# A change to a kernel

A Trainium2 kernel in Tile for eight cores. Each change is traced through the code before it is run; then its result is given, and at the end why.

## The inputs

From the reference program:

~~~python
D_MODEL = 1024
BATCH = 1
SEQ = 256
DEPTH = 2
HEAD_DIM = 64
H_A = 4
H_B = 4
H_C = 8
D_MIX = (H_A + H_B + H_C) * HEAD_DIM
IDX_HEADS = 8
IDX_DIM = 64
TOPK_MAX = 256
DILATIONS = ((128, 1), (512, 4), (2048, 16))
Q_BLOCK = 128
D_FF = 2816
N_MOD = 9
IN_COLS = 3 * D_MIX + IDX_HEADS * IDX_DIM + IDX_DIM + IDX_HEADS
EPS = 1e-6
kernel_name = 'hybrid_dsa_stickbreak_dilated_macaron_adaln'
_drawn_inputs = setup_float32
def setup_float32(seed: int = 0) -> dict:
    key = jax.random.key(0)
    ks = jax.random.split(key, 24)
    f32 = jnp.float32
    L, D = DEPTH, D_MODEL
    def nrm(k, shape, scale):
        return jax.random.normal(k, shape, f32) * scale
    def gain(k, shape):
        return 1.0 + 0.05 * jax.random.normal(k, shape, f32)
    return {
        'x': nrm(ks[0], (BATCH, SEQ, D), 1.0),
        'c': nrm(ks[1], (BATCH, D), 1.0),
        'w_ada': nrm(ks[2], (L, D, N_MOD * D), 0.5 * D ** -0.5),
        'b_ada': nrm(ks[3], (L, N_MOD * D), 0.02),
        'norm_ffn1': gain(ks[4], (L, D)),
        'w_gate1': nrm(ks[5], (L, D, D_FF), D ** -0.5),
        'w_up1': nrm(ks[6], (L, D, D_FF), D ** -0.5),
        'w_down1': nrm(ks[7], (L, D_FF, D), D_FF ** -0.5),
        'norm_mix': gain(ks[8], (L, D)),
        'w_in': nrm(ks[9], (L, D, IN_COLS), D ** -0.5),
        'qn_a': gain(ks[10], (L, HEAD_DIM)),
        'kn_a': gain(ks[11], (L, HEAD_DIM)),
        'qn_c': gain(ks[12], (L, HEAD_DIM)),
        'kn_c': gain(ks[13], (L, HEAD_DIM)),
        'g_out': gain(ks[14], (L, D_MIX)),
        'w_out': nrm(ks[15], (L, D_MIX, D), D_MIX ** -0.5),
        'norm_ffn2': gain(ks[16], (L, D)),
        'w_gate2': nrm(ks[17], (L, D, D_FF), D ** -0.5),
        'w_up2': nrm(ks[18], (L, D, D_FF), D ** -0.5),
        'w_down2': nrm(ks[19], (L, D_FF, D), D_FF ** -0.5),
    }
def setup_float32(seed=0):
    import zlib
    import numpy as np
    out = dict(_drawn_inputs(seed))
    spreads = {}
    factors = {'norm_ffn1': 3.479,
     'qn_a': 6.543,
     'kn_a': 7.548,
     'qn_c': 5.5,
     'kn_c': 6.939,
     'norm_ffn2': 4.286}
    for name, (base, spread) in spreads.items():
        noise = np.random.default_rng([zlib.crc32(name.encode()), seed]).standard_normal(out[name].shape)
        drawn = base * np.exp(spread * noise) if base else spread * noise
        out[name] = jnp.asarray(drawn.astype(out[name].dtype))
    for name, factor in factors.items():
        out[name] = (out[name] * factor).astype(out[name].dtype)
    return out
def setup_inputs():
    return {k: jnp.asarray(v).astype(jnp.bfloat16) for k, v in setup_float32(0).items()}
~~~

## The kernel

This version passes the check below. Parts that the changes do not touch are left out, as marked.

~~~python
import contextlib
import numpy as np
import concourse.bass as bass
from concourse import mybir
BF = mybir.dt.bfloat16
H16 = mybir.dt.float16
F32 = mybir.dt.float32
I32 = mybir.dt.int32
ALU = mybir.AluOpType
ACT = mybir.ActivationFunctionType
AX = mybir.AxisListType
GROUPS = [list(range(8))]
# ... lines 13 to 33 left out
def _consts():
# ... lines 35 to 42 left out
    c["ident16"] = np.eye(128, dtype=np.float16)
# ... lines 44 to 78 left out
def _body(tc, ins, out):
    nc = tc.nc
    cn = {k: nc.inline_tensor(v, name="c_" + k) for k, v in _consts().items()}
    with contextlib.ExitStack() as es:
# ... lines 83 to 85 left out
        def mm_tile(shape, dt=F32, name="mm"):
            return ps.tile(shape, dt, name=name, tag="mm", bufs=6)
        def sm_tile(shape, dt=F32, name="sm"):
            return ps.tile(shape, dt, name=name, tag="sm", bufs=2)
        def tmp(shape, dt, name, bufs=1):
            return rot.tile(shape, dt, name=name, tag=name, bufs=bufs)
        def mm(*a, **k):
            return nc.tensor.matmul(*a, **k)
# ... lines 94 to 96 left out
        def start(dst, src, after=None):
            i = nc.sync.dma_start(out=dst, in_=src)
# ... lines 99 to 103 left out
        def dma(dst, src):
            todo.append((dst, src))
        def issue(n=None, after=None):
            n = len(todo) if n is None else n
            for dst, src in todo[:n]:
                start(dst, src, after)
            del todo[:n]
        rows = pool.tile([64, 128], BF, name="rows")
        nc.vector.memset(rows[:], 0.0)
        ada = {0: pool.tile([128, 9216], BF, name="ada0"), 1: None}
        def load_ada(l, m0, m1):
            dma(ada[l][:, m0 * 1024:m1 * 1024], ins["w_ada"][l][:, m0 * 1024:m1 * 1024])
        def load_const(name, shape, src, dt):
            t = pool.tile(shape, dt, name=name)
            dma(t[:], src)
            return t
        crow = pool.tile([1, 128], BF, name="crow")
        nc.sync.dma_start(out=crow[:], in_=ins["c"][:, :])
        scr = pool.tile([128, 1], F32, name="scr")
        scr2 = pool.tile([128, 1], F32, name="scr2")
        nc.vector.memset(scr[:], 0.0)
        one = pool.tile([1, 1], BF, name="one")
        nc.vector.memset(one[:], 1.0)
        def table(fn):
            nc.scalar.activation(scr2[:], scr[:], fn)
        table(ACT.Silu)
        for m in (0, 1):
            load_ada(0, m, m + 1)
        issue()
        for i, n in enumerate(("norm_ffn1", "norm_mix", "norm_ffn2")):
            nc.scalar.dma_start(out=rows[18 + 2 * i:20 + 2 * i, :], in_=ins[n][:, :])
        ident16 = pool.tile([128, 128], H16, name="ident16")
        identb = pool.tile([128, 128], BF, name="identb")
        identf = pool.tile([128, 128], F32, name="identf")
        nc.sync.dma_start(out=ident16[:], in_=cn["ident16"][:, :])
        x0 = pool.tile([128, 2, 128], BF, name="x0")
        dma(x0[:], ins["x"][0].rearrange("(h p) f -> p h f", p=128))
        bada = ins["b_ada"].rearrange("l (m c) -> (l m) c", c=1024)
        pidp = nc.gpsimd.partition_id()
        nc.gpsimd.dma_start(out=rows[0:18, :], in_=bada[:, bass.ds(pidp * 128, 128)])
        pc_ = sm_tile([128, 1], name="pcond")
        mm(pc_[:], lhsT=crow[:], rhs=one[:], start=True, stop=True)
        cond = pool.tile([128, 1], H16, name="cond")
        nc.scalar.activation(cond[:], pc_[:], ACT.Silu)
        nc.vector.tensor_copy(identb[:], ident16[:])
# ... lines 149 to 165 left out
        def load_in(l, part):
            w = ins["w_in"][l]
            ti, th = win[l]
            if part == 0:
                s = w[:, 768:1352].rearrange("(j p) f -> p j f", p=128)
                for a in range(4):
                    dma(ti[:, 2 * a:2 * a + 2, 0:512], s[:, 2 * a:2 * a + 2, 0:512])
            else:
                dma(ti[:, :, 576:648], w[:, 1280:1352].rearrange("(j p) f -> p j f", p=128))
                dma(ti[:, :, 512:576], w[:, bass.ds(hd * 64 + 1608, 64)].rearrange("(j p) f -> p j f", p=128))
                for dst, off, idx in ((0, 0, hd), (64, 2120, pid), (128, 256, hd), (192, 2632, pid),
                                      (256, 512, hd), (320, 1864, hd), (384, 3144, pid), (448, 1352, hd)):
                    dma(th[:, :, dst:dst + 64], w[:, bass.ds(idx * 64 + off, 64)].rearrange("(j p) f -> p j f", p=128))
# ... lines 179 to 184 left out
        gu, wd, win, wo = {}, {}, {}, {}
        gu[0, 1] = load_gu(0, 1)
        issue(3)
        pid = nc.partition_id()
        hf = pid % 2
# ... lines 190 to 192 left out
        win[0] = alloc_in(0)
# ... lines 194 to 198 left out
        phalf = pool.tile([128, 8], F32, name="phalf")
        nc.vector.memset(phalf[:], -0.5)
# ... lines 201 to 205 left out
        def warm(n):
            t = mm_tile([128, 512], name="warm")
            for i in range(n):
                mm(t[:], lhsT=ident16[:], rhs=wz[:], start=True, stop=True)
        def exchange(dst, src, stream, **kw):
            with tc.collective(replica_groups=GROUPS, shared_outs=[dst], sems=1, stream=stream) as cc:
                (recv,) = cc.sems
                inc = cc.remote_dma_broadcast_einops(dst, src, remote_sem=recv, **kw)
                cc.wait_inc(recv, inc, acquire=[dst])
        def gather(dst, src, stream):
            exchange(dst, src, stream, repeat="R p f -> S p R f")
        def a2a(dst, src, stream):
            exchange(dst, src, stream, rearrange="R p S f -> S p R f")
# ... lines 219 to 222 left out
        def mods_send(l, ms, name):
            nm = len(ms)
            p = sm_tile([128, nm, 8], name="pm" + name)
            for i, m in enumerate(ms):
# ... lines 227 to 229 left out
            ms_ = pool.tile([128, 8, nm], F32, name="ms" + name)
            nc.scalar.copy(ms_[:], p[:].rearrange("p m b -> p b m"))
# ... lines 232 to 234 left out
        def mods_recv(l, mr, nm, name, spans):
            red = pool.tile([128, nm], F32, name="red" + name)
            first = nc.vector.tensor_reduce(out=red[:], in_=mr[:].rearrange("p r m -> p m r"), axis=AX.X, op=ALU.add)
# ... lines 238 to 242 left out
        def gain_cols(l, s0, s1):
            nc.vector.scalar_tensor_tensor(out=gain[l][:, s0:s1], in0=md[l][:, 3 * s0 + 1:3 * s1 - 1:3], scalar=1.0,
                                           in1=colt[:, 18 + 2 * s0 + l:17 + 2 * s1 + l:2], op0=ALU.add, op1=ALU.mult)
# ... lines 246 to 248 left out
        issue(2, mods_mm[-1])
# ... lines 250 to 265 left out
        nc.vector.tensor_copy(identf[:], ident16[:])
        pay0 = [col_pay() for _ in range(2)]
        def x_first(l, s, h):
# ... lines 269 to 271 left out
            nc.vector.tensor_scalar(out=pay[:, 0:128], in0=xT[h][:], scalar1=gain[l][:, s:s + 1], scalar2=None, op0=ALU.mult)
            nc.vector.tensor_copy(pay[:, 128:130], md[l][:, 3 * s:3 * s + 1].to_broadcast([128, 2]))
            return pay, sq
        def x_send(ctx, h, rcv):
            pay, sq = ctx
            st = sm_tile([128, 1], name="st")
            mm(st[:], lhsT=sq[:], rhs=cst[:], start=True, stop=True)
            x = nc.vector.tensor_scalar(out=pay[:, 130:132].bitcast(F32), in0=st[:], scalar1=EPS / 8, scalar2=None, op0=ALU.add)
            gather(rcv[:, h].bitcast(I32), pay[:].bitcast(I32), "AB"[h])
            return x
        sh = {}
        def shift_cols(l):
            p = pool.tile([128, 2], H16, name=f"shp{l}")
            nc.vector.tensor_copy(p[:], md[l][:, 3:4].to_broadcast([128, 2]))
            sh[l] = pool.tile([128, 8, 2], H16, name=f"sh{l}")
            gather(sh[l][:].bitcast(I32), p[:].bitcast(I32), "M")
        def new_rcv(l, s):
# ... lines 289 to 295 stand in the diff
            rb = [None, None]
            def r_first(h):
                ms = tmp([128, 1], F32, "msf", 2)
                nc.vector.tensor_reduce(out=ms[:], in_=rcv[:, h, :, 130:132].bitcast(F32).rearrange("p k c -> p c k"), axis=AX.X, op=ALU.add)
                rc = tmp([128, 1], F32, "rcf", 2)
                nc.gpsimd.tensor_tensor(out=rc[:], in0=ms[:], in1=phalf[:, 0:1], op=ALU.pow)
                return rc
            pend = []
            def block(h, b, rc=None, mid=None):
                o, n = MB[b]
                p = mm_tile([128, 2, 129], name="pgu")
                first = None
                for q, w in enumerate((wg, wu)):
                    if q and mid:
                        mid()
                    for j in range(8):
                        x = mm(p[0:n, q, :], lhsT=w[:, j, o:o + n], rhs=rcv[:, h, j, 0:129], start=(j == 0), stop=(j == 7))
                        first = first or x
                if rc is not None:
                    rp = sm_tile([128, 128], name="rp")
                    mm(rp[:], lhsT=rc[:].to_broadcast([128, 128]), rhs=identf[:], start=True, stop=True)
                    rb[h] = tmp([128, 128], F32, "rbf", 2)
                    nc.scalar.copy(rb[h][:], rp[:])
# ... lines 319 to 323 left out
                nc.scalar.activation(sg[0:n, :], t1[0:n, 0, :], ACT.Silu, bias=bc[0:n, 0:1])
                nc.vector.tensor_mul(t1[0:n, 1, :], p[0:n, 1, 0:128], rb[h][0:n, :])
                flush()
                def fin_():
                    nc.vector.scalar_tensor_tensor(out=hid[h][0:n, b, :], in0=t1[0:n, 1, :], scalar=bc[0:n, 1:2],
                                                   in1=sg[0:n, :], op0=ALU.add, op1=ALU.mult)
                pend.append(fin_)
                return first
            def flush():
                if pend:
                    pend.pop()()
            def down(h):
                flush()
                snd = tmp([128, 8, 128], H16, "snd", 2)
                p = [mm_tile([128, 2, 128], name="pd") for _ in range(4)]
                for b, (o, n) in enumerate(MB):
                    for r in range(8):
                        mm(p[r // 2][:, r % 2, :], lhsT=d[0:n, b, r * 128:(r + 1) * 128], rhs=hid[h][0:n, b, :],
# ... lines 342 to 349 stand in the diff
            def finish(h, rs):
                if nxt is None:
                    def last():
                        po = mm_tile([128, 128], name="po")
                        mm(po[:], lhsT=xT[h][:], rhs=identf[:], start=True, stop=False)
                        for k in range(8):
                            mm(po[:], lhsT=rs[:, k, :], rhs=dgate[:], start=False, stop=(k == 7))
                        xo = tmp([128, 128], BF, "xo", 2)
                        nc.vector.tensor_copy(xo[:], po[:])
                        gather(fin[:, h], xo[:], "AB"[h])
                        nc.sync.dma_start(out=out[0, h * 128:(h + 1) * 128, :], in_=fin[:, h].rearrange("p r f -> p (r f)"))
                    return last, lambda: None
                nl, ns, nr = nxt
                box = []
                def a():
                    acc = mm_tile([128, 128], name="acc")
                    for k in range(8):
                        mm(acc[:], lhsT=ident16[:], rhs=rs[:, k, :], start=(k == 0), stop=(k == 7))
                    residual(acc[:], l, s, h)
                    box.append(x_first(nl, ns, h))
                def b():
                    return x_send(box[0], h, nr)
                return a, b
            rc = r_first(0)
            issue(loads[0], block(0, 0, rc))
            prev[0]()
            block(0, 1, None, lambda: issue(loads[1], prev[1]()))
            block(0, 2)
            if nxt is None:
                dgate = tmp([128, 128], H16, "dgate")
                nc.vector.tensor_scalar(out=dgate[:], in0=ident16[:], scalar1=gates[l][:, s:s + 1], scalar2=None, op0=ALU.mult)
            if pre:
                pre[0]()
            fA = finish(0, down(0))
            rc = r_first(1)
            post = hook() if hook else None
            block(1, 0, rc)
# ... lines 387 to 391 left out
            if pre:
                pre[1]()
            return finish(1, down(1))
        def bias_cols(l, blocks, name):
            nb = len(blocks)
            pb = mm_tile([128, nb], name="pb")
# ... lines 398 to 401 left out
            bc = tmp([128, nb], F32, "bc" + name)
            for i, (w, o, n) in enumerate(blocks):
                if i == 0 or n < 128:
                    k = sum(x[2] == n for x in blocks)
                    nc.scalar.copy(bc[0:n, i:i + k], pb[0:n, i:i + k])
            bd = tmp([128, nb, 128], H16, "bd" + name)
            for i, (w, o, n) in enumerate(blocks):
                nc.vector.tensor_scalar(out=bd[0:n, i, :], in0=ident16[0:n, :], scalar1=bc[0:n, i:i + 1], scalar2=None, op0=ALU.mult)
            return bd
        def bias_row(l, parts):
            br = tmp([1, 200], H16, "brow")
            p = mm_tile([1, 200], name="pbr")
            d0 = 0
            for i, (w, o, n) in enumerate(parts):
                for j in range(8):
                    mm(p[:, d0:d0 + n], lhsT=sh[l][:, j, 0:1], rhs=w[:, j, o:o + n],
                       start=(j == 0 and i == 0), stop=(j == 7), skip_group_check=True)
                d0 += n
            nc.scalar.copy(br[:, 0:d0], p[:, 0:d0])
            return br
# ... lines 422 to 431 stand in the diff
            rib = tmp([128, 256], H16, "rib")
            rbq = tmp([128, 256], F32, "rbq")
            rib_q = rib[:, bass.ds(hf * 128, 128)]
            hs = (slice(0, 128), slice(128, 256))
            def own(j):
                return rm[:, bass.ds(hf, 1), j, 0:128].rearrange("p o t -> p (o t)")
            def stats(h):
# ... lines 439 to 445 stand in the diff
                nc.vector.tensor_mul(rinv[h][:], ms[h][:], rc[h][:])
            def spread(h):
                rp = sm_tile([128, 256], name="rp2")
                mm(rp[:, 128:256], lhsT=rinv[h][:].to_broadcast([128, 128]), rhs=identf[:], start=True, stop=False, skip_group_check=True)
                mm(rp[:, 0:128], lhsT=rc[h][:].to_broadcast([128, 128]), rhs=identf[:], start=False, stop=True, skip_group_check=True)
                nc.scalar.copy(rib[:, hs[h]], rp[:, 128:256])
                nc.scalar.copy(rbq[:, hs[h]], rp[:, 0:128])
            def proj_kk(h):
                for j in range(8):
                    x = mm(pkk[h][:], lhsT=ti[:, j, 512:640], rhs=rm[:, h, j, 0:128], start=(j == 0), stop=False, skip_group_check=True)
                    if h == 1 and j == 0:
                        issue(loads, x)
            def proj_qk(h, qs=(0, 1)):
                for q in qs:
                    for j in range(8):
                        mm(pqk[:, q, hs[h]], lhsT=th[:, j, q * 128:q * 128 + 128], rhs=rm[:, h, j, 0:128],
                           start=(h == 0 and q == 0 and j == 0), stop=False, skip_group_check=True)
            def proj_v(h):
                for j in range(8):
                    mm(pv[:, h, :], lhsT=rm[:, h, j, 0:128], rhs=th[:, j, 256:448], start=(h == 0 and j == 0), stop=False, skip_group_check=True)
            def rank1(dst, lhsT, rhs):
                mm(dst, lhsT=lhsT, rhs=rhs, start=False, stop=True, skip_group_check=True)
            KK = tmp([128, 256], H16, "KK")
            ki2 = tmp([128, 256], H16, "ki2")
            QK = tmp([128, 2, 256], H16, "QK")
            Q1, K1 = QK[:, 0, :], QK[:, 1, :]
            V = tmp([128, 2, 192], H16, "V")
            def evac_kk(h):
                nc.vector.tensor_mul(KK[:, hs[h]], pkk[h][:], rbq[:, hs[h]])
                nc.vector.tensor_mul(ki2[0:64, hs[h]], pkk[h][64:128, :], rbq[64:128, hs[h]])
            def evac_v(h):
                nc.scalar.mul(V[:, h, :], pv[:, h, :], rc[h][:])
            def norm0(h):
                sqk = tmp([128, 2, 128], F32, "sqk", 2)
                nc.scalar.activation(sqk[:], pqk[:, :, hs[h]], ACT.Square)
                return sqk
            def norm1(h, sqk):
                pn = sm_tile([128, 4], name="pn")
                for q in range(2):
                    mm(pn[:, 2 * q:2 * q + 2], lhsT=sqk[:, q, :], rhs=blk[:], start=True, stop=True)
# ... lines 486 to 492 stand in the diff
                nc.scalar.copy(nk2[:], nr[:].unsqueeze(2).to_broadcast([128, 4, 64]))
                pnb = sm_tile([128, 2, 128], name="pnb")
# ... lines 495 to 519 stand in the diff
                rank1(pqk[:, q, hs[0]], bd[:, q, :], rib[:, hs[0]])
            sqA = norm0(0)
            pv = mm_tile([128, 2, 192], name="pv")
# ... lines 523 to 529 stand in the diff
            pqi = [mm_tile([128, 2, 128], name="pqi") for _ in range(2)]
            def proj_qi(b):
                for j in range(8):
                    mm(pqi[b // 2][:, b % 2, :], lhsT=ti[:, j, b * 128:b * 128 + 128], rhs=own(j), start=(b % 2 == 0 and j == 0), stop=False, skip_group_check=True)
            def bias_qi(b):
                rank1(pqi[b // 2][:, b % 2, :], bi[:, b, :], rib_q)
            proj_qi(0)
            proj_qi(1)
            pwi = sm_tile([128, 8], name="pwi")
            for j in range(8):
                mm(pwi[:], lhsT=own(j), rhs=ti[:, j, 640:648], start=(j == 0), stop=False)
# ... lines 541 to 564 stand in the diff
                for g in range(2):
                    for q in range(2):
                        ksrc = (ki2 if q == 0 else KK)[64 * q:64 * q + 64, :]
# ... lines 568 to 574 stand in the diff
            mm(pqb[0:64, :], lhsT=bd[0:64, 3, 0:64], rhs=rib[0:64, bass.ds(hf * 128, 128)], start=False, stop=True)
            psc = sm_tile([128, 256], name="psc")
            for i, h in enumerate((0, 2, 1, 3, 4, 6, 5, 7)):
# ... lines 578 to 586 stand in the diff
                wk = S
                for it in range(8):
                    m8 = tmp([128, 8], F32, "m8", 2)
                    nc.vector.max(out=m8[:], in_=wk[:])
                    yield m8
                    if it < 7:
                        nwk = tmp([128, 256], F32, "wk", 2)
                        nc.vector.match_replace(out=nwk[:], in_to_replace=m8[:], in_values=wk[:], imm_value=-3.0e38)
                        wk = nwk
                        yield None
            tk = topk()
            def step(n):
                r = None
                for _ in range(n):
                    r = next(tk)
                return r
            proj_qk(1)
# ... lines 604 to 624 stand in the diff
            ab = tmp([128, 256], H16, "ab")
            nc.gpsimd.tensor_tensor(out=ab[:, ::-1], in0=pp[:, 0:256], in1=pp[:, 1:257], op=ALU.subtract)
            post = hook() if hook else None
            pl = mm_tile([128, 384], name="pl")
            for i in range(2):
                mm(pl[:], lhsT=ident16[:], rhs=biasc[:, i, :], start=(i == 0), stop=False, skip_group_check=True)
            pa = mm_tile([128, 256], name="pa")
            for i in range(2):
# ... lines 633 to 639 stand in the diff
            sto = tmp([128, 4], F32, "sto")
            pbt = mm_tile([128, 2, 128], H16, name="pbt")
            for b in range(2):
                nc.tensor.transpose(pbt[:, b, :], ab[:, b * 128:(b + 1) * 128], ident16[:])
            ptb = tmp([128, 2, 128], H16, "ptb")
            nc.scalar.copy(ptb[:], pbt[:])
            pob = mm_tile([128, 192], name="pob")
            for b in range(2):
                mm(pob[64:128, 0:128], lhsT=V[:, b, 64:128], rhs=ptb[:, b, :], start=(b == 0), stop=(b == 1))
            pobq = sm_tile([128, 64], name="pobq")
            for b in range(2):
                mm(pobq[:], lhsT=ptb[:, b, :], rhs=V[:, b, 64:128], start=(b == 0), stop=(b == 1))
            nc.scalar.mul(pay[64:128, 0:128], pob[64:128, 0:128], gcol[64:128, l:l + 1])
            nc.scalar.activation(sqo[:], pobq[:], ACT.Square, scale=1.0 / 16, accum_out=sto[:, 2:3])
# ... lines 654 to 664 stand in the diff
            pc = tmp([128, 384], H16, "pc")
            dg = tmp([128, 2, 128], H16, "dg")
            QB = ((0, 128), (128, 256))
            for q, (o, n) in enumerate(QB):
# ... lines 669 to 679 stand in the diff
                mm(pct[:, 1 + b, :], lhsT=pc[:, 128 + b * 128:256 + b * 128], rhs=dg[:, 1, :], start=True, stop=True)
            warm(1)
            ptc = tmp([128, 3, 128], H16, "ptc")
            nc.scalar.copy(ptc[:], pct[:])
            poc = mm_tile([64, 256], name="poc")
            mm(poc[:, 0:128], lhsT=V[:, 0, 128:192], rhs=ptc[:, 0, :], start=True, stop=True)
            for b in range(2):
                mm(poc[:, 128:256], lhsT=V[:, b, 128:192], rhs=ptc[:, 1 + b, :], start=(b == 0), stop=(b == 1))
            pocq = sm_tile([128, 2, 64], name="pocq")
            mm(pocq[:, 0, :], lhsT=ptc[:, 0, :], rhs=V[:, 0, 128:192], start=True, stop=True)
            for b in range(2):
                mm(pocq[:, 1, :], lhsT=ptc[:, 1 + b, :], rhs=V[:, b, 128:192], start=(b == 0), stop=(b == 1))
            mb = tmp([128, 256], F32, "mb")
            nc.vector.tensor_scalar(out=mb[:], in0=S[:], scalar1=m8[:, 7:8], scalar2=NEG, op0=ALU.is_lt, op1=ALU.mult)
            la2 = tmp([128, 256], F32, "la2")
            nc.vector.tensor_tensor_reduce(out=la2[:], in0=pa[:], in1=mb[:], scale=-1.0, scalar=3.0e38, op0=ALU.add, op1=ALU.min, accum_out=mx[:, 2:3])
            pac = tmp([128, 256], H16, "pac")
            nc.scalar.activation(pac[:], la2[:], ACT.Exp, bias=mx[:, 2:3], scale=-1.0, accum_out=lsum[:, 2:3])
            nc.vector.tensor_scalar(out=pay[0:64, 0:256], in0=poc[:], scalar1=gcol[0:64, l:l + 1], scalar2=None, op0=ALU.mult)
            nc.vector.reciprocal(rls[:, 2:3], lsum[:, 2:3])
            for h in range(2):
                nc.scalar.activation(sqo[:], pocq[:, h, :], ACT.Square, scale=512.0 ** -0.5, accum_out=sto[:, h:h + 1])
            pat = [mm_tile([128, 128], H16, name="pat") for _ in range(2)]
            for b in range(2):
                nc.tensor.transpose(pat[b][:], pac[:, b * 128:(b + 1) * 128], ident16[:])
            rlb = sm_tile([128, 64], name="rlb")
            for t in range(2):
# ... lines 707 to 713 stand in the diff
                                           in1=hmask[:], op0=ALU.add, op1=ALU.mult)
            oc = pool.tile([128, 8, 264], H16, name=f"oc{l}", tag="oc")
            gather(oc[:].bitcast(I32), pay[:].bitcast(I32), "A")
            rlbs = tmp([128, 64], F32, "rlbs")
            nc.scalar.copy(rlbs[:], rlb[:])
            poaq = sm_tile([128, 64], name="poaq")
            for b in range(2):
                mm(poaq[:], lhsT=pta[b][:], rhs=V[:, b, 0:64], start=(b == 0), stop=(b == 1))
            poa = mm_tile([128, 64], name="poa")
            for t in range(2):
                for b in range(2):
                    mm(poa[64 * t:64 * t + 64, :], lhsT=V[:, b, 0:64], rhs=pta[b][:, 64 * t:64 * t + 64], start=(b == 0), stop=(b == 1))
            pay2 = tmp([128, 68], H16, "pay2")
            nc.scalar.activation(sqo[:], poaq[:], ACT.Square, scale=rls[:, 3:4], accum_out=sto[:, 3:4])
            nc.vector.scalar_tensor_tensor(out=pay2[:, 0:64], in0=poa[:], scalar=gcol[:, 2 + l:3 + l], in1=rlbs[:], op0=ALU.mult, op1=ALU.mult)
            nc.vector.scalar_tensor_tensor(out=pay2[:, 64:68].bitcast(F32), in0=sto[:, 3:4].to_broadcast([128, 2]), scalar=EPS / 4,
# ... lines 730 to 739 stand in the diff
            pyc = [mm_tile([128, 128], name="pyc") for _ in range(2)]
# ... lines 741 to 747 stand in the diff
                    if k % 2 == 0:
                        mm(pyb[h][:], lhsT=oc[64:128, k + h, 0:128], rhs=wo[l][64:128, 4 + k // 2, :], start=(k == 0), stop=(k == 6))
            def heads_a(h):
                for kk in range(4):
                    for t in range(2):
                        w = wo[l][0:64, 8 + kk, :] if t == 0 else wo[l][64:128, kk, :]
                        x = mm(pya[h][64 * t:64 * t + 64, :], lhsT=od[64 * t:64 * t + 64, 2 * kk + h, 0:64], rhs=w, start=(kk == 0), stop=(kk == 3))
                return x
            def scale_cb(h):
                nc.scalar.mul(y3[h][:, 0, :], pyc[h][:], ro[:, h:h + 1])
                nc.vector.tensor_scalar(out=y3[h][:, 1, :], in0=pyb[h][:], scalar1=ro[:, 2 + h:3 + h], scalar2=None, op0=ALU.mult)
            pyt = [None, None]
            def join(h, gs):
                for g in gs:
                    mm(pyt[h][:], lhsT=y3[h][:, g, :], rhs=ident16[:], start=(g == 0), stop=(g == 2))
# ... lines 763 to 769 stand in the diff
            heads_a(1)
            for h in range(2):
                pyt[h] = sm_tile([128, 128], name="pyt")
                join(h, (0, 1))
            nc.vector.tensor_scalar(out=y3[0][:, 2, :], in0=pya[0][:], scalar1=ro[:, 4:5], scalar2=None, op0=ALU.mult)
            nc.scalar.mul(y3[1][:, 2, :], pya[1][:], ro[:, 5:6])
            join(0, (2,))
            join(1, (2,))
            residual(pyt[0][:], l, 1, 0)
            c0 = x_first(nxt[0], nxt[1], 0)
# ... lines 780 to 785 stand in the diff
        gain_cols(0, 0, 1)
        rcv = new_rcv(0, 0)
        for h in range(2):
# ... lines 789 to 795 stand in the diff
        gcol = pool.tile([128, 4], F32, name="gcol")
        gam = pool.tile([128, 2], F32, name="gam")
        for dst, off, idx in ((0, 512, pid), (64, 256, hd)):
            nc.scalar.dma_start(out=rows[32:34, dst:dst + 64], in_=ins["g_out"][:, bass.ds(idx * 64 + off, 64)])
        for dst in (0, 64):
            nc.scalar.dma_start(out=rows[34:36, dst:dst + 64], in_=ins["g_out"][:, bass.ds(hd * 64, 64)])
        for i, n in enumerate(("qn_a", "qn_c", "kn_a", "kn_c")):
            c0 = 64 * (i % 2)
            nc.scalar.dma_start(out=rows[36 + 2 * (i // 2):38 + 2 * (i // 2), c0:c0 + 64], in_=ins[n][:, :])
        def hook0():
            mrb = mods_send(0, [2, 3, 4], "b")
            rt2 = sm_tile([128, 32], BF, name="rt2")
            nc.tensor.transpose(rt2[:], rows[32:64, :], identb[32:64, 32:64])
            def post():
                nc.vector.tensor_copy(gcol[:], rt2[:, 0:4])
                colt2 = tmp([128, 4], F32, "colt2")
                nc.vector.tensor_copy(colt2[:], rt2[:, 4:8])
                nc.vector.scalar_tensor_tensor(out=gam[:], in0=colt2[:, 0:2], scalar=0.125, in1=colt2[:, 2:4], op0=ALU.mult, op1=ALU.mult)
# ... lines 814 to 817 left out
            return post
        def hook0b():
            mrd = mods_send(0, [5, 6, 7, 8], "d")
            def post():
                mods_recv(0, mrd, 4, "d", ((5, 9),))
                gain_cols(0, 2, 3)
                gate_cols(0, 1, 3)
            return post
        mrc = []
        def hook1a():
            mrc.append(mods_send(1, list(range(9)), "c"))
        def hook1():
            mods_recv(1, mrc[0], 9, "c", ((0, 9),))
            shift_cols(1)
            gain_cols(1, 0, 3)
            gate_cols(1, 0, 3)
        end = nop
# ... lines 835 to 842 stand in the diff
                maskb = load_const("maskb", [128, 256], cn["maskb"][bass.ds(hf, 1)].rearrange("o p f -> (o p) f"), H16)
                biasc = load_const("biasc", [128, 2, 384], cn["biasc"][bass.ds(pid, 1)].rearrange("o p s f -> (o p) s f"), H16)
                biasa = load_const("biasa", [128, 2, 256], cn["biasa"][bass.ds(pid, 1)].rearrange("o p s f -> (o p) s f"), H16)
                load_ada(0, 5, 7)
                load_ada(0, 7, 9)
                ada[1] = pool.tile([128, 9216], BF, name="ada1")
                for m in range(0, 9, 2):
                    load_ada(1, m, min(m + 2, 9))
                wo[0] = load_out(0)
                gu[0, 2] = load_gu(0, 2)
                wd[0, 2] = load_down(0, 2)
                n1 = len(todo)
                gu[1, 1] = load_gu(1, 1)
                wd[1, 1] = load_down(1, 1)
                win[1] = alloc_in(1)
                load_in(1, 1)
                load_in(1, 0)
                wo[1] = load_out(1)
            else:
                gu[1, 2] = load_gu(1, 2)
                wd[1, 2] = load_down(1, 2)
                n1 = None
            rcv2 = new_rcv(l, 2)
# ... lines 866 to 872 stand in the diff
~~~

## The check

Each version is built for the chip and then run in the instruction-level simulator with its race detector on. The run must end, and the outputs must be finite and agree with the reference within bounds. A version can fail by a data race, a semaphore race, a deadlock, NaN or inf, wrong values, a read of memory that it has not written, or a refusal by the build. The simulator fills memory that was never written with NaN and refuses most reads of bytes that still belong to an earlier tile. Tile gives a tile its slot at its first write; tiles of one tag take their slots in the order in which the code first writes them, while other ready work may be reordered; a deadlock over slots is found when the kernel is built. The race detector takes semaphore waits and drains, with what follows from them, as order. Queue order serves between TensorE's matmuls and transposes, except in the row-tile case below; on another engine it does not order a compute instruction's write after an earlier compute instruction's read, whatever the distance. It also counts as data races, when nothing orders them, two engines on one PSUM bank and 32-partition quadrant, reads included; two matmuls from different row tiles of one tiling mode into one bank and quadrant; and two Pool instructions in which different Q7 cores both read or both write the same 16 partitions, the cores being counted from each operand's start partition. A wait on an engine's compute instruction covers its earlier compute instructions. Most reads of SBUF or PSUM bytes last written under another tensor's name are refused, padding included.

## Change 1, to the kernel above

~~~diff
--- before.py
+++ after.py
@@ -289,7 +289,7 @@
             return pool.tile([128, 2, 8, PW], H16, name=f"rcv{l}{s}", tag=f"rcv{s}")
         def residual(p, l, s, h):
             nc.vector.scalar_tensor_tensor(out=xT[h][:], in0=p, scalar=gates[l][:, s:s + 1], in1=xT[h][:], op0=ALU.mult, op1=ALU.add)
-        def ffn(l, i, s, rcv, nxt, prev, loads=(0, 0, 0), hook=None, pre=None):
+        def ffn(l, i, s, rcv, nxt, prev, loads=(0, 0, 0, 0), hook=None, pre=None):
             wg, wu = gu[l, i]
             d = wd[l, i]
             hid = [tmp([128, 3, 128], H16, "hid", 2) for _ in range(2)]
@@ -342,8 +342,7 @@
                            start=(b == 0 and r % 2 == 0), stop=(b == 2), skip_group_check=True)
                 for r in range(4):
                     x = (nc.scalar.copy if r % 2 else nc.vector.tensor_copy)(snd[:, 2 * r:2 * r + 2, :], p[r][:])
-                if h == 0:
-                    issue(loads[2], x)
+                issue(loads[2 + h], x)
                 rs = pool.tile([128, 8, 128], H16, name=f"rs{l}{i}{h}", tag=f"rs{i}{h}")
                 a2a(rs[:], snd[:], "AB"[h])
                 return rs
@@ -422,10 +421,16 @@
         def bias_kq(l, box):
             ti, th = win[l]
             box.append(bias_cols(l, ((th, 0, 128), (th, 128, 128), (ti, 512, 128), (th, 448, 64)), "k"))
-        def bias_vi(l, box):
+        def bias_v(l, box):
             ti, th = win[l]
             box.append(bias_row(l, ((th, 256, 192), (ti, 640, 8))))
+        def bias_i(l, box):
+            ti, th = win[l]
             box.append(bias_cols(l, [(ti, b * 128, 128) for b in range(4)], "i"))
+        def rsqrt(dst, src, n):
+            t = tmp([128, n], F32, "ln", 2)
+            nc.scalar.activation(t[:], src, ACT.Ln)
+            nc.scalar.activation(dst, t[:], ACT.Exp, scale=-0.5)
         def mix(l, rm, nxt, prev, bias, loads, loads2, hook, hook2):
             ti, th = win[l]
             ms, rc, rinv, e2, pkk = ([None, None] for _ in range(5))
@@ -439,7 +444,7 @@
                 ms[h] = tmp([128, 1], F32, "ms", 2)
                 nc.vector.tensor_reduce(out=ms[h][:], in_=rm[:, h, :, 130:132].bitcast(F32).rearrange("p k c -> p c k"), axis=AX.X, op=ALU.add)
                 rc[h] = tmp([128, 1], F32, "rc", 2)
-                nc.gpsimd.tensor_tensor(out=rc[h][:], in0=ms[h][:], in1=phalf[:, 0:1], op=ALU.pow)
+                rsqrt(rc[h][:], ms[h][:], 1)
                 e2[h] = tmp([128, 1], F32, "e2", 2)
                 nc.vector.tensor_scalar(out=e2[h][:], in0=ms[h][:], scalar1=EPS, scalar2=None, op0=ALU.mult)
                 rinv[h] = tmp([128, 1], F32, "rinv", 2)
@@ -486,7 +491,7 @@
                 nv = tmp([128, 4], F32, "nv", 2)
                 nc.vector.tensor_scalar(out=nv[:], in0=pn[:], scalar1=1.0 / 64, scalar2=e2[h][:], op0=ALU.mult, op1=ALU.add)
                 nr = tmp([128, 4], F32, "nr", 2)
-                nc.gpsimd.tensor_tensor(out=nr[:], in0=nv[:], in1=phalf[:, 0:4], op=ALU.pow)
+                rsqrt(nr[:], nv[:], 4)
                 return nr
             def norm2(h, nr):
                 nk2 = tmp([128, 4, 64], F32, "nk2", 2)
@@ -495,25 +500,24 @@
                 for q in range(2):
                     mm(pnb[:, q, :], lhsT=nk2[:, 2 * q:2 * q + 2, :].rearrange("p a b -> p (a b)"), rhs=identf[:], start=True, stop=True)
                 nb = tmp([128, 2, 128], F32, "nb", 2)
-                if h == 0:
-                    nc.scalar.mul(nb[:, 0, :], pnb[:, 0, :], gam[:, l:l + 1])
-                    nc.scalar.copy(nb[:, 1, :], pnb[:, 1, :])
-                else:
-                    nc.scalar.copy(nb[:], pnb[:])
+                nc.scalar.mul(nb[:, 0, :], pnb[:, 0, :], gam[:, l:l + 1])
+                nc.scalar.copy(nb[:, 1, :], pnb[:, 1, :])
                 return nb
-            table(ACT.Exp)
+            table(ACT.Ln)
             pkk[0] = mm_tile([128, 128], name="pkk")
             proj_kk(0)
             stats(0)
             pqk = mm_tile([128, 2, 256], name="pqk")
             proj_qk(0)
+            fresh = not bias
             spread(0)
+            if fresh:
+                bias_kq(l, bias)
             prev[0]()
             prev[1]()
-            if not bias:
-                bias_kq(l, bias)
-                bias_vi(l, bias)
-            bd, br, bi = bias
+            if fresh:
+                bias_v(l, bias)
+            bd, br = bias[:2]
             rank1(pkk[0][:], bd[:, 2, :], rib[:, hs[0]])
             evac_kk(0)
             for q in range(2):
@@ -523,7 +527,11 @@
             proj_v(0)
             rank1(pv[:, 0, :], rib[0:1, hs[0]], br[:, 0:192])
             evac_v(0)
-            warm(2)
+            if fresh:
+                bias_i(l, bias)
+            else:
+                warm(2)
+            bi = bias[2]
             pkk[1] = mm_tile([128, 128], name="pkk")
             proj_kk(1)
             stats(1)
@@ -541,24 +549,24 @@
             spread(1)
             proj_qi(2)
             rank1(pkk[1][:], bd[:, 2, :], rib[:, hs[1]])
+            mm(pwi[:], lhsT=rib[0:1, bass.ds(hf * 128, 128)], rhs=br[:, 192:200], start=False, stop=True)
             evac_kk(1)
             bias_qi(0)
             bias_qi(1)
             qi = tmp([128, 4, 128], H16, "qi")
             nc.scalar.copy(qi[:, 0:2], pqi[0][:])
-            mm(pwi[:], lhsT=rib[0:1, bass.ds(hf * 128, 128)], rhs=br[:, 192:200], start=False, stop=True)
             wsel = tmp([128, 8], F32, "wsel")
             nc.vector.tensor_copy(wsel[:], pwi[:])
             wdg = tmp([128, 8, 128], H16, "wdg")
-            for h in (5, 7):
-                nc.gpsimd.tensor_scalar(out=wdg[:, h, :], in0=ident16[:], scalar1=wsel[:, h:h + 1], scalar2=None, op0=ALU.mult)
+            def wdiag(hh, eng):
+                for h in hh:
+                    eng.tensor_scalar(out=wdg[:, h, :], in0=ident16[:], scalar1=wsel[:, h:h + 1], scalar2=None, op0=ALU.mult)
+            wdiag((5, 7), nc.gpsimd)
             proj_qi(3)
             bias_qi(2)
             bias_qi(3)
             nc.scalar.copy(qi[:, 2:4], pqi[1][:])
-            nrA = norm1(0, sqA)
-            for h in (0, 2, 1, 3, 4, 6):
-                nc.vector.tensor_scalar(out=wdg[:, h, :], in0=ident16[:], scalar1=wsel[:, h:h + 1], scalar2=None, op0=ALU.mult)
+            wdiag((0, 2, 1, 3), nc.vector)
             rl = tmp([128, 8, 256], H16, "rl")
             for gp in range(2):
                 pr = [mm_tile([128, 2, 256], name="pr") for _ in range(2)]
@@ -568,7 +576,8 @@
                         mm(pr[q][:, g, :], lhsT=qi[64 * q:64 * q + 64, 2 * gp + g, :], rhs=ksrc, start=True, stop=True)
                 nc.vector.tensor_scalar(out=rl[:, 4 * gp:4 * gp + 3:2, :], in0=pr[0][:], scalar1=0.0, scalar2=None, op0=ALU.max)
                 nc.scalar.activation(rl[:, 4 * gp + 1:4 * gp + 4:2, :], pr[1][:], ACT.Relu)
-            nbA = norm2(0, nrA)
+                if gp == 0:
+                    wdiag((4, 6), nc.vector)
             pqb = sm_tile([128, 128], name="pqb")
             for j in range(8):
                 mm(pqb[0:64, :], lhsT=th[:, j, 448:512], rhs=own(j), start=(j == 0), stop=False)
@@ -578,9 +587,9 @@
                 mm(psc[:], lhsT=wdg[:, h, :], rhs=rl[:, h, :], start=(i == 0), stop=(i == 7))
             S = tmp([128, 256], F32, "S")
             nc.vector.tensor_add(S[:], psc[:], idxmask[:])
-            nc.vector.tensor_mul(QK[:, :, hs[0]], pqk[:, :, hs[0]], nbA[:])
             qbr = tmp([128, 128], F32, "qbr")
             nc.scalar.copy(qbr[0:64, :], pqb[0:64, :])
+            nrA = norm1(0, sqA)
             qb = tmp([128, 128], H16, "qb")
             nc.gpsimd.tensor_tensor(out=qb[0:64, :], in0=qbr[0:64, :], in1=rbq[0:64, bass.ds(hf * 128, 128)], op=ALU.mult)
             def topk():
@@ -604,21 +613,23 @@
             for q in range(2):
                 rank1(pqk[:, q, hs[1]], bd[:, q, :], rib[:, hs[1]])
             sqB = norm0(1)
+            nbA = norm2(0, nrA)
+            step(2)
+            nc.vector.tensor_mul(QK[:, :, hs[0]], pqk[:, :, hs[0]], nbA[:])
             pz = mm_tile([128, 256], name="pz")
             mm(pz[:], lhsT=ident16[:], rhs=maskb[:], start=True, stop=False)
             mm(pz[:], lhsT=qb[0:64, :], rhs=KK[0:64, ::-1], start=False, stop=True)
-            tz = tmp([128, 256], F32, "tz")
-            nc.scalar.activation(tz[:], pz[:], ACT.Tanh, scale=1.0 / 16)
+            zc = tmp([128, 256], F32, "tz")
+            nc.vector.tensor_scalar(out=zc[:], in0=pz[:], scalar1=640.0, scalar2=None, op0=ALU.min)
             uu = tmp([128, 256], F32, "uu")
-            nc.gpsimd.tensor_scalar(out=uu[:], in0=tz[:], scalar1=-0.5, scalar2=0.5, op0=ALU.mult, op1=ALU.add)
-            step(3)
+            nc.scalar.activation(zc[:], zc[:], ACT.Exp, scale=0.125)
+            nc.scalar.activation(zc[:], zc[:], ACT.Ln, bias=1.0)
+            nc.scalar.activation(uu[:], zc[:], ACT.Exp, scale=-1.0)
+            step(2)
             nrB = norm1(1, sqB)
             proj_v(1)
             rank1(pv[:, 1, :], rib[0:1, hs[1]], br[:, 0:192])
-            raw = tmp([128, 2, 128], F32, "raw")
-            nc.scalar.mul(raw[:, 0, :], pqk[:, 0, hs[1]], gam[:, l:l + 1])
-            nc.scalar.copy(raw[:, 1, :], pqk[:, 1, hs[1]])
-            step(1)
+            step(2)
             pp = tmp([128, 257], F32, "pp")
             nc.gpsimd.memset(pp[:, 0:1], 1.0)
             nc.vector.tensor_tensor_scan(out=pp[:, 1:257], data0=uu[:], data1=uu[:], initial=1.0, op0=ALU.mult, op1=ALU.bypass)
@@ -633,7 +644,7 @@
                 mm(pa[:], lhsT=ident16[:], rhs=biasa[:, i, :], start=(i == 0), stop=False, skip_group_check=True)
             nbB = norm2(1, nrB)
             evac_v(1)
-            nc.gpsimd.tensor_tensor(out=QK[:, :, hs[1]], in0=raw[:], in1=nbB[:], op=ALU.mult)
+            nc.vector.tensor_mul(QK[:, :, hs[1]], pqk[:, :, hs[1]], nbB[:])
             pay = tmp([128, 264], H16, "payo")
             nc.gpsimd.memset(pay[64:128, 128:256], 0.0)
             sqo = tmp([128, 64], F32, "sqo", 2)
@@ -654,11 +665,8 @@
             mm(pl[:, 0:128], lhsT=Q1[64:128, 0:128], rhs=K1[64:128, 0:128], start=False, stop=True, skip_group_check=True)
             mm(pl[:, 128:384], lhsT=Q1[64:128, 128:256], rhs=K1[64:128, :], start=False, stop=True, skip_group_check=True)
             mm(pa[:], lhsT=Q1[0:64, bass.ds(hf * 128, 128)], rhs=K1[0:64, :], start=False, stop=True, skip_group_check=True)
-            if hook2:
-                hook2()
-            else:
-                warm(5)
-            step(7)
+            warm(5)
+            step(3)
             mx = tmp([128, 3], F32, "mx")
             lsum = tmp([128, 3], F32, "lsum")
             rls = tmp([128, 4], F32, "rls")
@@ -669,11 +677,11 @@
                 nc.vector.tensor_reduce(out=mx[:, q:q + 1], in_=pl[:, o:o + n], axis=AX.X, op=ALU.max, negate=True)
             for q, (o, n) in enumerate(QB):
                 nc.scalar.activation(pc[:, o:o + n], pl[:, o:o + n], ACT.Exp, bias=mx[:, q:q + 1], accum_out=lsum[:, q:q + 1])
-            step(3)
+            step(4)
             nc.vector.reciprocal(rls[:, 0:2], lsum[:, 0:2])
             for q in range(2):
                 nc.scalar.mul(dg[:, q, :], ident16[:], rls[:, q:q + 1])
-            m8 = step(1)
+            m8 = step(2)
             pct = mm_tile([128, 3, 128], name="pct")
             mm(pct[:, 0, :], lhsT=pc[:, 0:128], rhs=dg[:, 0, :], start=True, stop=True)
             for b in range(2):
@@ -707,7 +715,7 @@
                 mm(rlb[64 * t:64 * t + 64, :], lhsT=rls[:, 2:3].to_broadcast([128, 64]), rhs=identf[:, 64 * t:64 * t + 64], start=True, stop=True)
             pta = [tmp([128, 128], H16, "pta", 2) for _ in range(2)]
             nc.vector.tensor_copy(pta[0][:], pat[0][:])
-            nc.scalar.copy(pta[1][:], pat[1][:])
+            nc.vector.tensor_copy(pta[1][:], pat[1][:])
             nc.vector.tensor_scalar(out=rls[:, 3:4], in0=rls[:, 2:3], scalar1=1.0 / 16, scalar2=None, op0=ALU.mult)
             nc.vector.tensor_scalar(out=pay[:, 256:260].bitcast(F32), in0=sto[:, 0:2], scalar1=EPS / 8, scalar2=None, op0=ALU.add)
             nc.vector.scalar_tensor_tensor(out=pay[:, 260:264].bitcast(F32), in0=sto[:, 2:3].to_broadcast([128, 2]), scalar=EPS / 4,
@@ -730,10 +738,12 @@
                                            in1=hmask[:], op0=ALU.add, op1=ALU.mult)
             od = pool.tile([128, 8, 68], H16, name=f"od{l}", tag="od")
             gather(od[:].bitcast(I32), pay2[:].bitcast(I32), "B")
-            table(ACT.Silu)
             if post:
                 post()
-            warm(4)
+            if hook2:
+                hook2()
+            else:
+                warm(4)
             so = tmp([128, 6], F32, "so")
             ro = tmp([128, 6], F32, "ro")
             y3 = [tmp([128, 3, 128], H16, "y3", 2) for _ in range(2)]
@@ -741,7 +751,7 @@
             pyb = [mm_tile([128, 128], name="pyb") for _ in range(2)]
             pya = [mm_tile([128, 128], name="pya") for _ in range(2)]
             nc.vector.tensor_reduce(out=so[:, 0:4], in_=oc[:, :, 256:264].bitcast(F32).rearrange("p k c -> p c k"), axis=AX.X, op=ALU.add)
-            nc.gpsimd.tensor_tensor(out=ro[:, 0:4], in0=so[:, 0:4], in1=phalf[:, 0:4], op=ALU.pow)
+            rsqrt(ro[:, 0:4], so[:, 0:4], 4)
             def heads_cb(h):
                 for k in range(8):
                     mm(pyc[h][:], lhsT=oc[0:64, k, hs[h]], rhs=wo[l][0:64, k, :], start=(k == 0), stop=(k == 7))
@@ -763,7 +773,7 @@
             heads_cb(0)
             heads_cb(1)
             nc.vector.tensor_reduce(out=so[:, 4:6], in_=od[:, :, 64:68].bitcast(F32).rearrange("p k c -> p c k"), axis=AX.X, op=ALU.add)
-            nc.gpsimd.tensor_tensor(out=ro[:, 4:6], in0=so[:, 4:6], in1=phalf[:, 0:2], op=ALU.pow)
+            rsqrt(ro[:, 4:6], so[:, 4:6], 2)
             for h in range(2):
                 scale_cb(h)
             heads_a(0)
@@ -780,6 +790,7 @@
             residual(pyt[1][:], l, 1, 1)
             x_send(c0, 0, nxt[2])
             c1 = x_first(nxt[0], nxt[1], 1)
+            table(ACT.Silu)
             issue(loads2, x_send(c1, 1, nxt[2]))
             warm(2)
         mods_recv(0, mra, 2, "a", ((0, 2),))
@@ -789,7 +800,7 @@
             nc.vector.tensor_scalar(out=pay0[h][:, 0:128], in0=xT[h][:], scalar1=gain[0][:, 0:1], scalar2=None, op0=ALU.mult)
             x = nc.vector.tensor_copy(pay0[h][:, 128:130], md[0][:, 0:1].to_broadcast([128, 2]))
             x = x_send((pay0[h], sq0[h]), h, rcv)
-        issue(None, x)
+        issue(6, x)
         warm(6)
         fin = pool.tile([128, 2, 8, 128], BF, name="fin")
         nop = (lambda: None, lambda: None)
@@ -835,8 +846,8 @@
         for l in range(2):
             rm = new_rcv(l, 1)
             bias = []
-            end = ffn(l, 1, 0, rcv, (l, 1, rm), end, (0, 0, 0) if l == 0 else (2, 3, 5), hook0 if l == 0 else None,
-                      None if l == 0 else (lambda: bias_kq(1, bias), lambda: bias_vi(1, bias)))
+            end = ffn(l, 1, 0, rcv, (l, 1, rm), end, (0, 0, 10, 3) if l == 0 else (2, 3, 5, 0), hook0 if l == 0 else None,
+                      None if l == 0 else (lambda: bias_kq(1, bias), lambda: (bias_v(1, bias), bias_i(1, bias))))
             if l == 0:
                 hmask = load_const("hmask", [128, 2], cn["hmask"][bass.ds(pid, 1)].rearrange("o p f -> (o p) f"), F32)
                 idxmask = load_const("idxmask", [128, 256], cn["idxmask"][bass.ds(hf, 1)].rearrange("o p f -> (o p) f"), F32)
@@ -866,7 +877,7 @@
             mix(l, rm, (l, 2, rcv2), end, bias, n1, 4 if l == 0 else 0, hook0b if l == 0 else None, hook1a if l == 0 else None)
             if l == 0:
                 rcv = new_rcv(1, 0)
-                end = ffn(0, 2, 2, rcv2, (1, 0, rcv), nop, (3, 0, 6), hook1)
+                end = ffn(0, 2, 2, rcv2, (1, 0, rcv), nop, (3, 0, 6, 0), hook1)
             else:
                 end = ffn(1, 2, 2, rcv2, None, nop)
                 end[0]()
~~~

### Trace

1. The hunks, in order.
- `ffn` gets a four-entry `loads`; `down` runs `issue(loads[2 + h], x)` for both halves.
- `bias_vi` splits into `bias_v` and `bias_i`. A new `rsqrt` uses tag "ln", two slots, F32 `[128, n]`, with ScalarE Ln then Exp.
- `stats`, `norm1` and both `ro` sites replace the Pool `pow` by `rsqrt`.
- `norm2` applies `gam` for both h.
- `table(ACT.Exp)` becomes `table(ACT.Ln)`. `bias_kq`, `bias_v` and `bias_i` are placed separately, touching "mm" tiles `pb` and `pbr`.
- The `pwi` closing matmul moves up; `wdg` diagonals are grouped by `wdiag`.
- `norm1(0)`, `norm2(0)` and the first `QK` product move later (tag "sm", tile `pqk`).
- Tanh becomes min, Exp, Ln, Exp in `zc`/`uu`. `step` counts change. `raw` goes, and the second `QK` product reads `pqk` on VectorE.
- `hook2` moves after gather "B"; `pta[1]` moves to VectorE; `table(ACT.Silu)` moves to the end.
- `issue(None, x)` becomes `issue(6, x)`; call sites pass four-entry loads and split bias lambdas.

2. Loads arity. The tuples are `(0, 0, 10, 3)`, `(2, 3, 5, 0)`, `(3, 0, 6, 0)` and the default of four zeros, so `loads[2 + h]` with h = 0, 1 is always in range. A zero gives `n = 0`, not None, and issues nothing.

3. Does `issue(6, x)` leave a needed tile unwritten? 6 + 10 + 3 = 19 entries go out before `mix` of layer 0. The queue is filled partly in lines 190 to 192 and 194 to 198, which are left out. The printed `load_in` gives 4 for part 0 and 2 + 8 = 10 for part 1. `down(0)` reads `wd[0, 1]` before its own issue, and `hook0` reads `ada` chunks 2 to 4 after it. The total queued cannot be formed, so this neither closes nor fails.

4. Bias lists. On the fresh path `bias_kq` appends entry 0 and `bias_v` entry 1, then `bd, br = bias[:2]`; `bias_i` appends entry 2 before `bi = bias[2]`. `fresh` is taken before the first append. On layer 1 `pre[0]` appends entry 0 and `pre[1]` appends entries 1 and 2. Every index exists.

5. "mm" slots, six, taken at first write. Fresh path: `pkk[0]`, `pqk`, `pb`, `acc`, `pbr`, `pv`, `pb`, `pkk[1]`, two `pqi`. `pb` is freed by its ScalarE copies, `acc` by `residual`, `pbr` by the `br` copy, `pkk[0]` by `evac_kk(0)`. At the two `pqi` the tiles that must remain are `pqk`, `pv`, `pkk[1]` and the two themselves: five. Each `pr` pair comes after the `qi` copies that free `pqi`. At `pl` and `pa` the live tiles are `pqk`, `pv`, `pz`, `pl`, `pa`: five at most. `pqk` now lives until the `QK[:, :, hs[1]]` product, which the code places before `pbt`. None of its inputs waits for a later "mm" tile. No cycle.

6. "sm" slots, two. The order is `rp2`, `pwi`, `rp2`, `pqb`, `psc`, `pn`, `pnb`, `pn`, `pnb`, with `pm` of `hook0b` before the last `pnb`. `pqb` needs the second `rp2` freed by the two `spread` copies, while `pwi` occupies the other slot. `psc` needs `pwi` freed by `wsel`; the closing matmul of `pwi` needs `rib` of both halves, the second of them made by the second `rp2`. `pn` needs `pqb` freed by `qbr`, and `pnb` needs `psc` freed by `S`. All releasing instructions come earlier in the code. In the tail `rlb` is copied to `rlbs` and `poaq` is squared; `pm` of the moved `hook1a` needs one of those two slots, not a later tile. It closes.

7. Top-k count. Eight `m8` yields and seven None yields make 15. The new steps are 2 + 2 + 2 + 3 + 4 + 2 = 15; the removed ones were 3 + 1 + 7 + 3 + 1 = 15. The last `step(2)` takes yields 14 and 15, and the 15th is `m8` of `it = 7`. The threshold `m8[:, 7:8]` is right.

8. Operands and arithmetic. `QK` on VectorE reads one PSUM tensor and one SBUF tensor, which the Trainium skill's PSUM page allows (at most one PSUM tensor input). `gam` times `pnb` for h = 1 replaces `gam` times `raw`, the same product. `exp(-0.5 ln v)` is `v ** -0.5`; `stats` sums positive terms plus EPS, so v > 0. For the gate, tanh gave 0.5 - 0.5 tanh(z/16) = 1/(1 + exp(z/8)). The new chain gives exp(-ln(1 + exp(z/8))), the same. With the clip at 640 the exponent is at most 80, about 5.5e34, finite in F32. A large negative mask gives exp 0, ln 1 = 0, `uu` = 1. This closes as finite.

9. `rsqrt` tile: "ln" appears with widths 1, 4 and 2, and slots are sized to the largest. Each width is written whole by Ln and read by the following Exp, so no padding is read. In-place `zc` has the same input and output addresses and data dependences between the instructions.

10. The prefetch `table(ACT.Ln)`. The body is `nc.scalar.activation(scr2[:], scr[:], fn)`, a real ACTIVATE on data. `scr` is written by `nc.vector.memset(scr[:], 0.0)`, and no other printed line writes it. Scale and bias are not given, so the input is 0 in all 128 partitions. Is the result harmless for each function used? Silu(0) = 0 and the removed Exp(0) = 1 are finite. Ln(0) is minus infinity. The Trainium skill's ScalarE page says ±0 after the affine is short-circuited to a per-function constant, and for a logarithm the mathematical value there is -inf.

11. Does that -inf reach anything? `scr2` is only a destination in the printed lines, so no output takes it. It is nonetheless a non-finite value written by an instruction at the start of `mix` in both layers, on every core and every schedule. The outcomes listed for the check include NaN or inf on the way to an output, not only in an output. The other Ln inputs (`ms`, `nv`, `so`, `zc` with bias 1.0) are positive, so this dummy is the one non-finite Ln.

12. Remaining places. `hook2` still precedes `hook1`, which reads `mrc[0]`, and the `ada[1]` entries fall inside `n1`, issued at `proj_kk(1)`. `pta[1]` on VectorE reads `pat[1]`, its own "mm" tile. `wdiag` covers heads 5, 7, 0, 2, 1, 3, 4, 6, all eight, before `psc`. `x` in `down` is the last copy, defined for both halves.

13. Weighing. Slots, counts, bias lists and algebra close. The load counts cannot be closed because their queue is left out. The certain event is Ln of a zeroed `scr`, met in the first `mix` and independent of schedule. The forecast is an inf on the way; the uncertainty is whether a value only parked in `scr2` is counted.

Verdict before the run: it produces NaN or inf (chance of passing: 29 in 100).

### Result

The version produced NaN or inf.

~~~text
concourse.bass_interp.WorkerFailure: Worker process crashed during simulation: 1 (exit code 1), 2 (exit code 1), 3 (exit code 1), 4 (exit code 1), 5 (exit code 1), 6 (exit code 1), 7 (exit code 1), 8 (exit code 1)
Worker 1 raised bass_rust.NonfiniteError: dt.float32@scr_110_set:[[1, 128], [1, 1]]_acted has 128 nonfinite elements, 100%
(The other workers' errors are in this exception's `raised`, and on stderr.)
~~~

## Trying a fix

Steps 10 and 11 found it: `dt.float32@scr_110_set`, shown as `[[1, 128], [1, 1]]`, is the zeroed `scr`, and its 128 nonfinite elements are the Ln results. The dummy input must be finite under Silu and Ln alike; 1.0 in the memset keeps the prefetch.

~~~diff
--- before.py
+++ after.py
@@ -122,5 +122,5 @@
         scr = pool.tile([128, 1], F32, name="scr")
         scr2 = pool.tile([128, 1], F32, name="scr2")
-        nc.vector.memset(scr[:], 0.0)
+        nc.vector.memset(scr[:], 1.0)
         one = pool.tile([1, 1], BF, name="one")
         nc.vector.memset(one[:], 1.0)
~~~

Ln(1) is 0 and Silu(1) is about 0.73, so both dummy activations stay finite, and no tile, slot or wait is added. The printed code reads `scr` only in `table`; a left-out reader is unlikely. The larger risk lies behind the stop: the issue counts of 6, 10 and 3, and the new Ln and Exp chain with the clip at 640, have not yet run through. The steps on slots and algebra favour a pass. Chance of passing: 82 in 100.

The patched version passed the check.

The patched version passed on the first try, so the finite input is enough for the check; it was not run on a chip. The patch only quiets the check: `scr2` has no printed reader, so the outputs are what they would have been. It gives up nothing of the change and adds no wait. That a left-out reader of `scr` is unlikely was a guess at left-out lines. The printed code shows no other place to mend.

## Why change 1 failed

The deciding rule comes from the message: a non-finite result of an activation is refused where it is produced, even if nothing reads it.

The memset and the helper `table` also stand in the passing kernel. There the arguments `ACT.Silu` and `ACT.Exp` protected them, since both functions are finite at 0. Change 1 put `ACT.Ln` in place of `ACT.Exp`.

On a chip the infinity would stay in `scr2`, which no printed line reads, so only the checker objects.

The trace in hindsight. Step 10 decided it. Step 6 has a false sequence: "The order is `rp2`, `pwi`, `rp2`" leaves out the "sm" tile `st`, which `prev[1]()` makes through `x_send` between the first `rp2` and `pwi`; its slot conclusion for the later tiles does not change. The 19 queue entries of step 3 hold only if counted from `issue(6, x)` on, since earlier `issue` calls send more. Step 11 misstates the check, whose printed text lists NaN or inf without saying "on the way to an output". The first result settles the doubt of step 13: a value parked in `scr2` counts. Step 3 was left open because of left-out queue lines. The patched version differs from the failing one only in the memset, so the load counts, slots and gate algebra it shares passed the check.

To carry over. When a change swaps the function given to a dummy table-warming activation, evaluate the new function at the constant the dummy input holds: a zero that suits Silu and Exp is not finite under Ln, and this check rejects the result even when it is unread.
